# A change to a kernel

A Trainium2 kernel in raw Bass. Each change is traced through the code before it is run; then its result is given, and at the end why.

## The inputs

From the reference program:

~~~python
D_MODEL = 1024
BATCH = 1
SEQ = 512
DEPTH = 2
DEC_BATCH = 8
DEC_SEQ = 1
PAST_LEN = 4096
PAGE_SIZE = 128
N_MIXERS = 2
N_S5 = (DEPTH + 1) // 2
N_HG = DEPTH // 2
S5_GROUP = 16
S5_GROUPS = D_MODEL // S5_GROUP
S5_STATE = 64
S5_DT_MIN = 0.001
S5_DT_MAX = 0.1
HG_DK = 128
HG_HEADS = D_MODEL // HG_DK
HG_DV = D_MODEL // HG_HEADS
HG_WIDTH = HG_HEADS * HG_DK
HG_CHUNK = 64
N_MEM = 256
MEM_HEADS = 4
MEM_HD = D_MODEL // MEM_HEADS
FFN_DIM = 2816
EPS = 1e-6
kernel_name = "hybrid_s5_hgrn2_macaron_memxattn_step"
~~~

The reference program's inputs, by name, type and shape:

~~~text
x_prompt: float32 [1, 512, 1024]
x_sample: float32 [8, 1, 1024]
mem_prompt: float32 [1, 256, 1024]
state_s5_re: float32 [1, 8, 64, 64]
state_s5_im: float32 [1, 8, 64, 64]
state_hgrn: float32 [1, 8, 8, 128, 128]
cache_mem_k: float32 [2, 8, 256, 4, 256]
cache_mem_v: float32 [2, 8, 256, 4, 256]
ffn1_norm: float32 [2, 1024]
ffn1_w_in: float32 [2, 1024, 5632]
ffn1_w_out: float32 [2, 2816, 1024]
mix_norm: float32 [2, 1024]
xattn_norm: float32 [2, 1024]
mem_norm: float32 [2, 1024]
xattn_w_q: float32 [2, 1024, 1024]
xattn_w_kv: float32 [2, 1024, 2048]
xattn_w_o: float32 [2, 1024, 1024]
ffn2_norm: float32 [2, 1024]
ffn2_w_in: float32 [2, 1024, 5632]
ffn2_w_out: float32 [2, 2816, 1024]
s5_a_re: float32 [1, 64, 64]
s5_a_im: float32 [1, 64, 64]
s5_log_dt: float32 [1, 64]
s5_b_re: float32 [1, 64, 64, 16]
s5_b_im: float32 [1, 64, 64, 16]
s5_c_re: float32 [1, 64, 16, 64]
s5_c_im: float32 [1, 64, 16, 64]
s5_d: float32 [1, 64, 16]
s5_w_glu: float32 [1, 1024, 2048]
hg_w_in: float32 [1, 1024, 4096]
hg_lb_logits: float32 [2, 1024]
hg_norm: float32 [1, 128]
hg_w_out: float32 [1, 1024, 1024]
final_norm: float32 [1024]
~~~

## The kernel

This version passes the check below. Parts that the changes do not touch are left out, as marked.

~~~python
import math
import numpy as np
import concourse.bass as bass
from concourse import mybir
F32 = mybir.dt.float32
F32R = mybir.dt.float32r
I32 = mybir.dt.int32
ALU = mybir.AluOpType
ACT = mybir.ActivationFunctionType
AX = mybir.AxisListType
P = 128
D = 1024
KD = D // P
SEQ = 512
NS = 8
NT = SEQ + NS
HT = NT // 2
HALVES = (slice(0, SEQ // 2), slice(SEQ // 2, NT))
DEPTH = 2
FFN = 2816
FH = FFN // P // 2
NM = 256
MH = 4
EPS = 1e-6
SG, SC, SP_, CS = 64, 16, 64, 8
NJ = SG // 2
NC = SEQ // CS
CB = 8
UC = NC + 2 * NS
YC = NC + NS
HH = 8
HC = 64
NHC = SEQ // HC
# ... lines 34 to 43 stand in the diff
    def link(self, ins):
        ins.then_inc(self.sem, 1)
        self.n += 1
        self.eng.wait_ge(self.sem, self.off + self.n)
    def loop(self, i, first, per):
        self.off = (i - first) * per
        self.start, self.per = self.n, per
    def done(self, turns):
        assert self.n == self.start + self.per, (self.n - self.start, self.per)
        self.n = self.start + self.per * turns
        self.off = 0
BLOCKS = [("ffn1", 0), ("s5", 0), ("xattn", 0), ("ffn2", 0), ("ffn1", 1), ("hgrn", 1), ("xattn", 1), ("ffn2", 1)]
GAIN_ROW = {"ffn1": V_FFN1, "s5": V_MIX, "hgrn": V_MIX, "xattn": V_XA, "ffn2": V_FFN2}
class Groups:
    def __init__(self, groups, filled, emptied, banks=4):
        self.groups, self.filled, self.emptied, self.banks = groups, filled, emptied, banks
    def before(self, q, engine):
        return sum(g[2] == engine for g in self.groups[:q])
    def reuse(self, eng, q):
        if q >= self.banks:
            owner = self.groups[q - self.banks][2]
            eng.wait_ge(self.emptied[owner], self.before(q - self.banks + 1, owner))
    def all_emptied(self, eng, q):
        for owner, semaphore in self.emptied.items():
# ... lines 68 to 72 left out
    def first(self, what):
        return next(q for q, g in enumerate(self.groups) if g[0] == what)
    def at(self, what, a):
        return next(q for q, g in enumerate(self.groups) if g[:2] == (what, a))
    def after(self, what):
        return 1 + max(q for q, g in enumerate(self.groups) if g[0] == what)
def streams():
    out = []
    for block, layer in BLOCKS:
# ... lines 82 to 84 left out
        elif block == "s5":
            out += [("glu", layer, 8, KD)]
        elif block == "hgrn":
            out += [("hg_in", layer, 2 * HH, KD), ("hg_out", layer, 4, KD)]
        else:
            out += [("xq", layer, 4, KD), ("xo", layer, 4, KD)]
    return out
LAST = {"ffn1": "ffn1_out1", "ffn2": "ffn2_out1", "s5": "glu", "hgrn": "hg_out", "xattn": "xo"}
FIRST = {"ffn1": "ffn1_in0", "ffn2": "ffn2_in0", "hgrn": "hg_in", "xattn": "xq"}
def trunk_kernel(nc, i_, o_):
    ST = streams()
    first_pair, at_pair = {}, 0
    for name, layer, pairs, _ in ST:
        first_pair[name, layer] = at_pair
# ... lines 99 to 102 left out
    norm_of = {(FIRST[b], l): r for r, (b, l) in enumerate(BLOCKS) if b in FIRST}
    norm_after = {(LAST[b], l): r + 1 for r, (b, l) in enumerate(BLOCKS)}
    split_norms = [r for r, (b, l) in enumerate(BLOCKS) if b in FIRST]
# ... lines 106 to 114 left out
    CH = FH * P * 4
# ... lines 116 to 127 left out
    raw = at("raw", [P, 2, FH, P], F32, o_raw)
    w_hi = at("w_hi", [P, 2, FH, P], F32R, o_wh)
    w_lo = at("w_lo", [P, 2, FH, P], F32R, o_wl)
    wf_hi = at("wf_hi", [P, 2, CH // 4], F32R, o_wh)
    wf_lo = at("wf_lo", [P, 2, CH // 4], F32R, o_wl)
# ... lines 133 to 135 left out
    HID = {pitch: [at(f"g{pitch}_{part}", [P, KD, pitch], F32R, o_hid + o)[:, :, 0:NT] for part, o in (("hi", 0), ("lo", G_LO))]
           for pitch in set(HID_PITCH.values())}
# ... lines 138 to 171 left out
    kv_raws, kv_his, kv_los = (raw, kvr1), (w_hi, kvh1), (w_lo, kvl1)
# ... lines 173 to 305 left out
    hi_ready = sem("hi_ready")
# ... lines 307 to 353 left out
    kv_raw = [sem("kv_raw0"), sem("kv_raw1")]
    kv_hi, kv_lo, kv_mm, kv_ev = sem("kv_hi"), sem("kv_lo"), sem("kv_mm"), sem("kv_ev")
    kv_tr, kv_ev2, kv_vout = sem("kv_tr"), sem("kv_ev2"), sem("kv_vout")
    kv_kout = [sem("kv_kout0"), sem("kv_kout1")]
    y_gained, y_tr, y_scale, y_out = sem("y_gained"), sem("y_tr"), sem("y_scale"), sem("y_out")
    y_evac = {"act": sem("y_evac_act"), "dve": sem("y_evac_dve")}
    def weights(n, i, j):
        name, layer, _, kt = ST[n]
        if name[:3] == "ffn" and name[4:7] == "_in":
            half = int(name[7])
            w, c = i_[f"ffn{name[3]}_w_in"][layer], (i + half * FH) * P + j * FFN
        elif name[:3] == "ffn":
            half = int(name[8])
            w = i_[f"ffn{name[3]}_w_out"][layer][half * FH * P:(half + 1) * FH * P, :]
            c = (2 * i + j) * P
        elif name == "glu":
            return i * P, i_["s5_w_glu"][0].rearrange("(k p) (a n) -> p k a n", p=P, a=2)[:, :, 1 - j, :]
        elif name == "hg_in":
            w, c = i_["hg_w_in"][0], i // 2 * P + (2 + j if i % 2 else 1 - j) * D
        elif name == "hg_out":
            w, c = i_["hg_w_out"][0], (2 * i + j) * P
        elif name == "xq":
            w, c = i_["xattn_w_q"][layer], (2 * i + j) * P
        else:
# ... lines 378 to 384 stand in the diff
        if unrolled(n):
            for i in range(pairs):
                body(p0 + i, i, i == 0, i == pairs - 1)
                if hook is not None:
                    hook(name, layer, i)
            return
        body(p0, 0, True, False)
        with eng.Fori(0, pairs - 2) as i:
            body(p0 + 1 + i, 1 + i, False, False)
        body(p0 + pairs - 1, pairs - 1, False, True)
    def chunk_after(n, j, last):
# ... lines 396 to 403 stand in the diff
    def hidden_tiles(n):
        return HID[HID_PITCH[ST[n][:2]]] if ST[n][:2] in HID_PITCH else (h_hi, h_lo)
    def hg_chunk(h, ahead):
        return number("hg_in", 1) if 2 * h + ahead < 2 * HH else number("hg_out", 1)
    def from_hidden(name):
        return FH if name[:3] == "ffn" and "_out" in name else KD if name in ("glu", "xo", "hg_out") else 0
    def hidden_before(n):
        return sum(from_hidden(s_[0]) for s_ in ST[:n])
    def number(name, layer=0):
        return next(n for n, s_ in enumerate(ST) if s_[:2] == (name, layer))
    def gate_base(n):
        per = {"ffn1_in0": FH, "ffn1_in1": FH, "ffn2_in0": FH, "ffn2_in1": FH, "hg_in": 2 * HH}
        return sum(per.get(s_[0], 0) for s_ in ST[:n])
    def is_in(name):
        return name[:3] == "ffn" and "_in" in name
    def is_out(name):
        return (name[:3] == "ffn" and "_out" in name) or name in ("xo", "hg_out")
    def wait(eng, semaphore, value):
        if isinstance(value, int) and value <= 0:
            return
        eng.wait_ge(semaphore, value)
    def kv_column(l, c):
        return i_["xattn_w_kv"][l].rearrange("(k p) n -> p k n", p=P)[:, :, c * P:(c + 1) * P]
    def kv_bank(c):
# ... lines 428 to 431 left out
    KV_STEP = {("ffn1_in0", 1, i): i - 1 for i in range(1, FH)}
    KV_STEP.update({("ffn1_in1", 1, i): FH - 1 + i for i in range(KV - FH + 1)})
    LB_DIFF, LB_EXP, LB = (("ffn1_in1", 1, i) for i in (7, 8, 9))
    KV_OPEN, KV_CLOSE = ("ffn1_in0", 1, 0), ("ffn1_in1", 1, KV - FH + 1)
# ... lines 436 to 482 left out
    PREP = {("ffn1_in0", 0, 0): (0, 4), ("ffn1_in0", 0, 2): (4, 9), ("ffn1_in0", 0, 3): (9, 10)}
    K_OUT = {}
    for a in range(8):
        PREP["ffn1_out0" if a < 4 else "ffn1_in1", 0, a if a < 4 else 2 * a - 7] = (len(made), len(made) + 3)
        K_OUT["ffn1_out0" if a < 2 else "ffn1_in1", 0, a + 2 if a < 2 else a - 2 if a < 4 else 2 * a - 5] = a
        made += [("F", 2 * a, "act"), ("F", 2 * a + 1, "act"), ("K", a, "act")]
    S5P = Groups(made, s5p_fill, s5p_void, banks=4)
    MEM_NORM = {("ffn1_in0", 0, 4 + v // 2, v % 2): v for v in range(3)}
    MEM_SPLIT = {("ffn1_in0", 0, 5 + (v + 1) // 2, (v + 1) % 2): (v // 4, KD // 4 * (v % 4)) for v in range(8)}
    MEM_PARK = {("ffn1_in0", 0, 8): 0, ("ffn1_in0", 0, 10): 1}
    SINES = ("ffn1_in0", 0, 5)
# ... lines 494 to 515 left out
    for q, (what, a, _) in enumerate(made):
# ... lines 517 to 537 left out
    s5_norm = next((r for r, (b, l) in enumerate(BLOCKS) if b == "s5"), None)
# ... lines 539 to 551 left out
    def table_part(eng, link, out, n, m, signs, j0, j1, tmp):
# ... lines 553 to 556 left out
        for e, sign in enumerate(signs):
# ... lines 558 to 561 left out
    with block:
        @block.sync
        def _(sp):
# ... lines 565 to 573 left out
            def early_caches(layer, i):
                if i == 0:
                    sp.wait_ge(chunk_done, 2 * first_pair["xq", layer] + 1)
# ... lines 577 to 582 left out
            def caches(layer):
                G, X = XAG[layer], xa[layer]
                sp.wait_ge(chunk_done, 2 * first_pair["xo", layer])
# ... lines 586 to 597 left out
            def s5_parameters():
                sp.dma_start(min_[:], i_["mem_prompt"][0].rearrange("(t p) d -> p t d", p=P)).then_inc(mem_loaded, 16)
                for q, name in enumerate(("s5_a_re", "s5_a_im")):
# ... lines 601 to 603 left out
            def s5_matrices(i):
                if i == 1:
                    for q, name in enumerate(("s5_c_re", "s5_c_im")):
# ... lines 607 to 614 left out
            def kv_memory(l):
                if l:
                    sp.wait_ge(chunk_done, 2 * first_pair["ffn2_in0", 0])
# ... lines 618 to 620 left out
                for u, t in enumerate((m_hi, m_lo)):
                    sp.dma_start(t[l][:].bitcast(F32), mem_split[l, u]).then_inc(mem_in[l], 16)
            def kv_load(l, c):
# ... lines 624 to 626 left out
                elif l == 0:
                    sp.wait_ge(lo_ready, 2 * first_pair["glu", 0] - 1 + c)
# ... lines 629 to 638 left out
            def s5_loads():
                sp.wait_ge(chunk_done, 2 * first_pair["ffn1_out1", 0])
                for part, name in enumerate(("state_s5_re", "state_s5_im")):
# ... lines 642 to 649 left out
                for half in range(2):
                    j_ = slice(half * NJ // 2, (half + 1) * NJ // 2)
                    for u, t in enumerate(wCS):
# ... lines 653 to 668 left out
                for kind, q in S5_ORDER:
                    if kind == "kv" and q + 4 < KV:
                        kv_load(0, q + 4)
                    elif kind == "kv" and q + 2 < KV:
                        sp.wait_ge(kv_lo, q + 3)
                        column, src = weights(number("glu"), 0, q + 4 - KV)
                        sp.dma_start(raw[:, q + 4 - KV, 0:KD, :], src[:, :, bass.ds(column, P)])\
# ... lines 676 to 683 left out
            def s5_states_out():
# ... lines 685 to 690 left out
                for q, name in enumerate(("s5_re_s", "s5_im_s")):
# ... lines 692 to 699 left out
            def sample_states_in(h):
# ... lines 701 to 703 left out
                elif h == 0:
                    sp.wait_ge(chunk_done, 2 * first_pair["hg_in", 1])
# ... lines 706 to 708 left out
            def hook(name, layer, i):
# ... lines 710 to 735 left out
                if KV_STEP.get(at_, 0) >= 1 and KV_STEP[at_] + 1 < KV:
                    kv_load(1, KV_STEP[at_] + 1)
            def stream(n):
                def body(p, i, first, last):
                    if first and ST[n][0] == "glu":
# ... lines 741 to 743 left out
                    for j in range(2):
                        column, src = weights(n, i, j)
                        wait(sp, lo_ready, 2 * p + j - 1)
                        sp.dma_start(raw[:, j, 0:ST[n][3], :], src[:, :, bass.ds(column, P)])\
                            .then_inc(raw_arrived[j], 16)
                        if first and j == 1 and ST[n][:2] == ("ffn1_in0", 0) and s5_norm is not None:
                            s5_parameters()
                        if ST[n][:2] == ("ffn1_in0", 0) and (i, j) in ((1, 1), (3, 1), (4, 1)) and s5_norm is not None:
                            s5_matrices(i)
                        if first and j == 0 and ST[n][0] == "xo":
                            caches(ST[n][1])
                        if first and j == 1 and ST[n][0] == "hg_out":
# ... lines 756 to 758 left out
                if ST[n][0] == "xq":
                    for i in range(ST[n][2]):
                        body(first_pair[ST[n][:2]] + i, i, i == 0, i == ST[n][2] - 1)
# ... lines 762 to 765 left out
                if ST[n][0] == "glu":
                    for i in range(ST[n][2]):
                        body(first_pair[ST[n][:2]] + i, i, i == 0, i == ST[n][2] - 1)
                    return
                if ST[n][0] == "hg_in":
                    for i in range(ST[n][2]):
                        body(first_pair[ST[n][:2]] + i, i, i == 0, i == ST[n][2] - 1)
# ... lines 773 to 791 left out
            if any(s_[0] == "hg_out" for s_ in ST):
                sp.wait_ge(hg["state_out"], 16 * HH)
        @block.gpsimd
        def _(pool):
# ... lines 796 to 810 left out
                else:
                    ins.then_inc(squares_done, 1)
            pool.wait_ge(squares_done, 1)
            pool.wait_ge(s5_rows, 48)
            step.link(pool.tensor_copy(prow[64:96, :].rearrange("j (g p) -> j g p", g=2),
                                       ldrow[64:96, :].unsqueeze(2).to_broadcast([32, 2, 64])))
            pool.nop().then_inc(s5_small, 1)
            S5P.all_emptied(pool, S5P.at("m", 3) + 1)
            step.link(pool.tensor_tensor(m_acc[:], mT[:, 0, :], mT[:, 0, :], ALU.mult))
            for m in range(1, KD):
                step.link(pool.tensor_tensor(m_sq[:], mT[:, m, :], mT[:, m, :], ALU.mult))
                ins = pool.tensor_tensor(m_acc[:], m_acc[:], m_sq[:], ALU.add)
                if m < KD - 1:
                    step.link(ins)
                else:
                    ins.then_inc(mem_squares, 1)
            def kv_low(l):
                for c in range(KV):
                    e, v = c % 2, KV * l + c
                    wait(pool, kv_lo, v)
                    pool.wait_ge(kv_hi, v + 1)
                    pool.tensor_tensor(kv_los[l][:, e, 0:KD, :], kv_raws[l][:, e, 0:KD, :],
                                       kv_his[l][:, e, 0:KD, :].bitcast(F32), ALU.subtract).then_inc(kv_lo, 1)
            def squares(n, r):
                one = ST[n][0] == "glu"
                pool.wait_ge(sums_done, r)
                def body(p, i, first, last):
                    if not first and not last:
                        step.loop(i, 1, 2 if one else 4)
                    for j in range(1 if one else 2):
                        m = i if one else 2 * i + j
                        pool.wait_ge(used[1 if one else j], p + 1)
                        if first and j == 0:
                            step.link(pool.tensor_tensor(acc[:], xT[:, 0, :], xT[:, 0, :], ALU.mult))
                            continue
                        if last and j == 1 and r in (s5_norm, NORMS - 1):
                            continue
                        step.link(pool.tensor_tensor(sqt[:], tile(xT, m), tile(xT, m), ALU.mult))
                        ins = pool.tensor_tensor(acc[:], acc[:], sqt[:], ALU.add)
                        if last and j == (0 if one or r in (s5_norm, NORMS - 1) else 1):
                            ins.then_inc(squares_done, 1)
                        else:
                            step.link(ins)
                    if not first and not last:
                        step.done(ST[n][2] - 2)
                over_pairs(pool, n, body)
            def attend(layer):
                pool.wait_ge(chunk_done, 2 * first_pair["xq", layer] + 1)
                pool.memset(pZ[:], 0.0).then_inc(xa[layer]["zeros"], 1)
            def fused(out, in0, scalar, in1, op0, op1):
                step.link(pool.tensor_scalar(bTmp[:, 0:NJ], in0, scalar, None, op0))
                step.link(pool.tensor_tensor(out, bTmp[:, 0:NJ], in1, op1))
            def expm1(x, k, r, q, s2, out_e, out_x):
                link = step.link
                link(pool.tensor_scalar(x, x, -87.0, 88.0, ALU.max, ALU.min))
                link(pool.tensor_scalar(k, x, 1.0 / math.log(2.0), 12582912.0, ALU.mult, ALU.add))
                link(pool.tensor_scalar(k, k, 12582912.0, None, ALU.subtract))
                fused(r, k, -0.693359375, x, ALU.mult, ALU.add)
                fused(r, k, 2.12194440e-4, r, ALU.mult, ALU.add)
                link(pool.tensor_scalar(q, r, 1.0 / 40320, None, ALU.mult))
                for f in (5040, 720, 120, 24, 6, 2, 1):
                    fused(q, q, 1.0 / f, r, ALU.add, ALU.mult)
                link(pool.tensor_scalar(smi[:], k, 127.0, 8388608.0, ALU.add, ALU.mult))
                two_k = smi[:].bitcast(F32)
                link(pool.tensor_tensor(q, q, two_k, ALU.mult))
                if out_x is not None:
                    link(pool.tensor_tensor(out_x, q, two_k, ALU.add))
                if out_e is not None:
                    fused(out_e, two_k, -1.0, q, ALU.add, ALU.add)
            def s5_discretize():
# ... lines 881 to 954 left out
            def rotations():
# ... lines 956 to 994 left out
                pool.wait_ge(chunk_done, 2 * first_pair["ffn1_out1", 0])
# ... lines 996 to 1001 left out
                pool.wait_ge(chunk_done, 2 * first_pair["ffn1_out1", 0] + 1)
# ... lines 1003 to 1008 left out
            def hgrn_constants():
                pool.wait_ge(chunk_done, 2 * first_pair["ffn1_out1", 1])
# ... lines 1011 to 1014 left out
                for u, level in enumerate(LEVELS):
# ... lines 1016 to 1033 left out
            def hg_in():
                for h in range(HH):
                    e = h % 2
                    pool.wait_ge(gated, 2 * h + 1)
                    for u, level in enumerate(LEVELS):
# ... lines 1039 to 1046 left out
                    pool.tensor_tensor(inQ[e][:], inQ[e][:], hgQ[e][:, 0:SEQ], ALU.mult).then_inc(hg["scaled_pool"], 1)
            for n in range(len(ST)):
                if ST[n][:2] == ("ffn1_in0", 0) and s5_norm is not None:
                    s5_discretize()
                if ST[n][:2] == ("ffn1_out1", 0):
                    rotations()
                    squares(n, norm_after[ST[n][:2]])
                    s5()
                    continue
                if ST[n][:2] == ("ffn1_out1", 1):
                    hgrn_constants()
                if ST[n][0] == "hg_in":
                    hg_in()
                if ST[n][0] == "xo":
                    attend(ST[n][1])
                if ST[n][:2] in norm_after:
                    squares(n, norm_after[ST[n][:2]])
                if ST[n][:2] == ("ffn1_in0", 1):
                    kv_low(1)
        @block.scalar
        def _(act):
            step = Chain(act, act_step)
            def split(p, j, n):
                if n is None:
# ... lines 1071 to 1077 stand in the diff
                               scale=1.0 / D).then_inc(root_done, 1)
            def gain_hi(m, row):
                act.activation(tile(a_hi, m), tile(xT, m), ACT.Copy,
                               scale=vec[:, bass.ds(row + m, 1)]).then_inc(a_hi_done, 1)
            for name, row in (("ffn1_norm", V_FFN1), ("mix_norm", V_MIX), ("xattn_norm", V_XA), ("mem_norm", V_MEM),
                              ("ffn2_norm", V_FFN2), ("hg_lb_logits", V_LB)):
                act.dma_start(vrows[row:row + 2 * KD, :], i_[name].rearrange("l (k p) -> (l k) p", p=P))\
                    .then_inc(vrows_loaded, 16)
            act.dma_start(vrows[V_FIN:V_FIN + KD, :], i_["final_norm"].rearrange("(k p) -> k p", p=P))\
                .then_inc(vrows_loaded, 16)
            act.dma_start(vrows[V_D:V_D + KD, :], i_["s5_d"][0].rearrange("(k g) c -> k (g c)", k=KD))\
                .then_inc(vrows_loaded, 16)
            act.dma_start(vrows[V_HG:V_HG + 1, :], i_["hg_norm"]).then_inc(vrows_loaded, 16)
            for t in range(4):
                act.wait_ge(in_tr, 2 * t + 2)
                act.activation(xT[:, KD // 2:KD, t * P:(t + 1) * P],
                               mis[:, (2 * t + 1) % 4, :].rearrange("p (k t) -> p k t", k=4), ACT.Copy)\
                    .then_inc(in_evac["act"], 1)
            act.wait_ge(consts_done, 4)
            act.wait_ge(vec_done, 1)
            act.wait_ge(in_evac["dve"], 5)
            act.wait_ge(in_evac["act"], 4)
            for m in range(KD):
                if m == 2:
                    split(0, 0, 0)
                gain_hi(m, NORM_ROW[0])
            for m, t in enumerate((t1, t2, t3, t4)):
                act.activation(t[:], xT[:, KD // 2 + m, :], ACT.Square).then_inc(squares_act, 1)
            def kv_split(l, c):
# ... lines 1107 to 1110 left out
                else:
                    act.wait_ge(chunk_done, 2 * first_pair["ffn2_in0", 0] if l else 2 * first_pair["glu", 0] - 1 + c)
                act.activation(kv_his[l][:, e, 0:KD, :], kv_raws[l][:, e, 0:KD, :], ACT.Copy).then_inc(kv_hi, 1)
            def kv_evacuate(l, c):
# ... lines 1115 to 1121 left out
                act.activation(dst, kv_bank(c)[:, 0:NM], ACT.Copy).then_inc(kv_ev, 1)
            def kv_tokens(l, c):
# ... lines 1124 to 1126 left out
                if c < KD:
# ... lines 1128 to 1130 left out
                    act.activation(kst[l][e][:], src, ACT.Copy).then_inc(kv_ev2, 1)
# ... lines 1132 to 1136 left out
                act.activation(vM[l][:, :, m * P:(m + 1) * P], src, ACT.Copy).then_inc(kv_ev2, 1)
# ... lines 1138 to 1152 left out
            def prepare(first, end):
                G = S5P
                for q, (what, a, owner) in list(enumerate(G.groups))[first:end]:
# ... lines 1156 to 1164 left out
                    elif what == "F":
                        act.activation(sTF[a // 8][:, a // 2 % 4, :, 2 * (a % 2):2 * (a % 2) + 2, :],
                                       bank.rearrange("p (j e n) -> p e j n", j=2, e=2), ACT.Copy)\
                            .then_inc(s5p_void["act"], 1)
                    else:
                        wait(act, s5_k_out, 16 * CS * a)
                        act.activation(sKst[:], bank[0:2 * SC, :].rearrange("p (j n) -> p j n", j=4), ACT.Copy)\
                            .then_inc(s5p_void["act"], 1)
            def memory(*at_):
                if at_ in MEM_SPLIT:
                    l, m0 = MEM_SPLIT[at_]
                    act.wait_ge(mem_normed, 2)
                    for m in range(m0, m0 + KD // 4):
                        g = V_MEM + KD * l + m
                        act.activation(mg_hi[l][:, m, :], mT[:, m, :], ACT.Copy, scale=vec[:, g:g + 1]).then_inc(mem_hi, 1)
# ... lines 1180 to 1195 left out
            def attend(layer):
                G, X = XAG[layer], xa[layer]
                x_hi, _ = hidden_tiles(number("xo", layer))
                for q, (what, a, owner) in enumerate(G.groups):
                    bank = xa_bank(q)
                    if what == "O":
# ... lines 1202 to 1205 left out
                        act.activation(x_hi[:, 2 * h + e, 0:SEQ], bank, ACT.Copy).then_inc(X["o_hi"], 1)
                    if what == "V":
                        act.wait_ge(X["fill"], q + 1)
                        act.activation(x_hi[:, 0:KD, SEQ:NT].rearrange("p (h d) b -> p h d b", d=2), rows_of(bank),
                                       ACT.Copy).then_inc(h_hi_done, KD)
                    if owner != "act":
                        continue
                    if what == "Q":
                        act.wait_ge(X["fill"], q + 1)
                        for f in range(2):
                            rows = slice(64 * f, 64 * f + NS)
                            ins = act.activation(qrow[rows, :], bank[rows, :], ACT.Copy)
# ... lines 1218 to 1228 left out
                    elif what == "P":
# ... lines 1230 to 1233 left out
                        act.activation(pT[:, h % 2, :, 256 * e:256 * e + 256],
                                       bank.rearrange("p (m t) -> p m t", m=2), ACT.Copy).then_inc(X["void"]["act"], 1)
# ... lines 1236 to 1243 left out
            def s5():
                G, p0 = S5G, first_pair["ffn1_out1", 0]
                act.wait_ge(s5_rot, 1)
                for f in range(7):
# ... lines 1248 to 1250 left out
                    act.activation(z[:, :, 0:NC], xT[:, f, 0:SEQ].rearrange("p (n s) -> p s n", s=CS), ACT.Copy, scale=gain)
                    act.activation(z[:, 0, NC:YC], xT[:, f, SEQ:NT], ACT.Copy, scale=gain)
                    act.activation(z[:, CS - 1, YC:UC], xT[:, f, SEQ:NT], ACT.Copy, scale=gain).then_inc(s5_packed, 1)
# ... lines 1254 to 1256 left out
                act.wait_ge(used[1], first_pair["glu", 0])
# ... lines 1258 to 1264 left out
                def hidden(tiles):
                    for k in tiles:
                        G.emptied_of(act, "y", (k, 1))
                        act.activation(hidden_tiles(number("glu"))[0][:, k, :], u32[:, k, :], ACT.Copy).then_inc(h_hi_done, 1)
                for kind, q in S5_ORDER:
                    if kind == "kv":
                        kv_step(0, q)
                        if q == KV - 1:
                            act.wait_ge(kv_mm, KV - 1)
                            split(first_pair["glu", 0], 0, number("glu"))
# ... lines 1275 to 1283 left out
                    if what == "X":
# ... lines 1285 to 1287 left out
                        for u in range(4):
                            ins = act.activation(dst[:, u], src[:, u], ACT.Copy, scale=scale[:, u:u + 1])
# ... lines 1290 to 1300 left out
                    elif what == "y":
# ... lines 1302 to 1307 left out
                        if e:
                            hidden({5: range(3), 6: range(3, 5), 7: range(5, KD)}.get(f, ()))
                        continue
                    act.activation(dst, src, ACT.Copy).then_inc(s5_void["act"], 1)
                    if (what, a) == ("FU", 15):
                        act.activation(spare, eps[:, 0:1], ACT.Gelu_apprx_tanh)
            def hg_in():
                G, x, p0 = HG, hidden_before(number("hg_out", 1)), first_pair["hg_in", 1]
                POOLS = 2 + len(LEVELS)
                for h in range(HH + 3):
# ... lines 1318 to 1320 left out
                    if 0 <= e < HH:
                        q = G.at("S", e)
                        act.wait_ge(hg["fill"], q + 1)
                        act.activation(sRow[:].rearrange("p a b -> p (a b)"), hg_bank(q)[:, 0:2 * P], ACT.Copy)\
                            .then_inc(hg["void_act"], 1)
                    if 0 <= g < HH:
                        for what, dst in (("V", vTok), ("K", kTok)):
                            q = G.at(what, g)
                            act.wait_ge(hg["fill"], q + 1)
                            act.activation(dst[:].rearrange("p a b -> p (a b)"), hg_bank(q), ACT.Copy)\
# ... lines 1331 to 1345 left out
                    if 0 <= d < HH:
                        G.emptied_of(act, "R", (d, 1))
                        act.activation(h_hi[:, d, :], hO[:, d, :], ACT.Copy).then_inc(h_hi_done, 1)
# ... lines 1349 to 1354 left out
                    if h < HH:
# ... lines 1356 to 1358 left out
                        act.activation(hgK[b][:], hgK[b][:], ACT.Copy, scale=lbv[:, 5, h:h + 1])
# ... lines 1360 to 1387 left out
                    if 0 <= g < HH:
                        act.wait_ge(rows_in[g % 2], 16 * (1 + g // 2 + 1))
                        for s_ in range(NS):
                            ins = act.activation(sS[g % 2][:, s_], sS[g % 2][:, s_], ACT.Copy, scale=fS[g % 2][:, s_:s_ + 1])
# ... lines 1392 to 1399 left out
                    if 0 <= g < HH:
                        for odd in range(2):
                            q = G.at("O", (g, odd))
                            act.wait_ge(hg["fill"], q + 1)
                            act.activation(hO[:, g, 0:SEQ].rearrange("p (t a c) -> p t a c", a=2, c=HC)[:, :, odd],
                                           hg_bank(q)[:, 0:SEQ // 2].rearrange("p (t c) -> p t c", c=HC), ACT.Copy)\
                                .then_inc(hg["void_act"], 1)
            def stream(n):
                name, layer, pairs, kt = ST[n]
                r, after, g0 = norm_of.get((name, layer)), gain_after.get((name, layer)), gate_base(n)
                def body(p, i, first, last):
                    for j in range(2):
                        if name == "glu" and first and j == 0:
                            act.wait_ge(kv_mm, KV)
                        if (j == 0 or not first or r is None) and not (name == "hg_out" and first and j == 0):
                            split(p + j, 1 - j, chunk_after(n, j, last))
                        if j == 0 and first and r is not None:
                            root(r)
                            split(p + 1, 0, chunk_after(n, 1, last))
# ... lines 1419 to 1421 left out
                        elif is_in(name):
                            act.wait_ge(used[1], p + 1)
                            act.activation(tile(h_hi, i), t3[:], ACT.Copy).then_inc(h_hi_done, 1)
                        if name == "glu" and j == 0:
# ... lines 1426 to 1432 left out
                        elif after is not None and j == 1:
                            if first and name == "glu":
# ... lines 1435 to 1437 left out
                        if unrolled(n) and j == 0:
                            memory(name, layer, i, 0)
                over_pairs(act, n, body, hook)
            for n in range(len(ST)):
                if ST[n][0] == "glu":
# ... lines 1443 to 1446 left out
                if ST[n][0] == "xo":
                    attend(ST[n][1])
                stream(n)
            p0 = first_pair["ffn2_out1", DEPTH - 1]
            act.wait_ge(chunk_done, 2 * p0)
            for m in range(KD):
                act.wait_ge(used[m % 2], p0 + m // 2 + 1)
                if m == KD - 1:
                    act.activation(t2[:], xT[:, m, :], ACT.Square).then_inc(y_gained, 1)
                act.activation(yG[:, m, :], xT[:, m, :], ACT.Copy, scale=vec[:, V_FIN + m:V_FIN + m + 1])\
                    .then_inc(y_gained, 1)
                if m == KD - 3:
                    act.activation(t1[:, 5:6], eps[:, 0:1], ACT.Sqrt)
            act.wait_ge(sums_done, NORMS)
            act.activation(t1[:, 0:4], mis[:, 0, 0:4], ACT.Sqrt, bias=eps[:, 0:1], scale=1.0 / D)
            act.activation(t1[0:NS, 4:5], mis[0:NS, 0, 4:5], ACT.Sqrt, bias=eps[0:NS, 0:1],
                           scale=1.0 / D).then_inc(root_done, 1)
            act.wait_ge(y_scale, 1)
            for t in range(5):
                rows = P if t < 4 else NS
                act.wait_ge(y_tr, y_order.index((t, 0)) + 1)
                dst = yout[:, t, 0:512] if t < 4 else ysout[:, 0:512]
                act.activation(dst, y_bank(t, 0)[0:rows, :], ACT.Copy, scale=rstd[0:rows, t:t + 1])\
                    .then_inc(y_evac["act"], 1)
        @block.vector
        def _(dve):
            step = Chain(dve, dve_step)
            def split(p, j, n):
# ... lines 1475 to 1481 stand in the diff
                dve.scalar_tensor_tensor(out=tile(a_lo, m), in0=tile(xT, m),
                                         scalar=vec[:, bass.ds(NORM_ROW[r] + m, 1)],
                                         in1=tile(a_hi, m).bitcast(F32), op0=ALU.mult,
                                         op1=ALU.subtract).then_inc(a_lo_done, 1)
            def reciprocal(r):
                dve.wait_ge(root_done, r + 1)
                step.link(dve.reciprocal(rstd[:], t1[:]))
            for t in range(4):
                dve.wait_ge(in_tr, 2 * t + 1)
                dve.tensor_copy(xT[:, 0:KD // 2, t * P:(t + 1) * P],
                                mis[:, 2 * t % 4, :].rearrange("p (k t) -> p k t", k=4)).then_inc(in_evac["dve"], 1)
            dve.wait_ge(vec_tr, 1)
            dve.tensor_copy(vec[:], lin[:, 0, 0, 0:NVEC]).then_inc(vec_done, 1)
            dve.wait_ge(in_tr, 9)
            dve.tensor_copy(xT[:, :, SEQ:NT], lin[:, 1, 0, 0:KD * NS].rearrange("p (k b) -> p k b", k=KD))\
                .then_inc(in_evac["dve"], 1)
            for m in range(KD):
                if m == 2:
                    split(0, 0, 0)
                gain_lo(m, 0)
            def attend(layer):
                G, X, link = XAG[layer], xa[layer], step.link
                x_hi, x_lo = hidden_tiles(number("xo", layer))
                dve.wait_ge(used[1], first_pair["xo", layer])
# ... lines 1506 to 1514 left out
                for q, (what, a, owner) in enumerate(G.groups):
# ... lines 1516 to 1551 left out
                    if what == "O":
                        h, e = a
                        dve.wait_ge(X["o_hi"], 2 * h + e + 1)
                        dve.tensor_tensor(x_lo[:, 2 * h + e, 0:SEQ], bank, x_hi[:, 2 * h + e, 0:SEQ].bitcast(F32),
# ... lines 1556 to 1561 left out
                    elif what == "V":
                        dve.wait_ge(h_hi_done, hidden_before(number("xo", layer)) + KD)
                        hi, lo = (t[:, 0:KD, SEQ:NT].rearrange("p (h d) b -> p h d b", d=2) for t in (x_hi, x_lo))
                        dve.tensor_tensor(lo, rows_of(bank), hi.bitcast(F32), ALU.subtract).then_inc(h_lo_done, KD)
            def prepare(first, end):
                G = S5P
                for q, (what, a, owner) in list(enumerate(G.groups))[first:end]:
# ... lines 1569 to 1596 left out
            def memory(*at_):
                if MEM_NORM.get(at_) == 0:
# ... lines 1599 to 1614 left out
            def s5():
# ... lines 1616 to 1618 left out
                dve.wait_ge(used[1], first_pair["glu", 0])
# ... lines 1620 to 1633 left out
                for q, (what, a, owner) in enumerate(G.groups):
# ... lines 1635 to 1642 left out
                    if (what, a) == ("Y", (7, 1)):
                        split(first_pair["glu", 0], 0, number("glu"))
# ... lines 1645 to 1670 left out
                h0 = hidden_before(number("glu"))
                x_hi, x_lo = hidden_tiles(number("glu"))
                for k in range(KD):
                    dve.wait_ge(h_hi_done, h0 + k + 1)
                    dve.tensor_tensor(x_lo[:, k, :], u32[:, k, :], x_hi[:, k, :].bitcast(F32), ALU.subtract)\
# ... lines 1676 to 1731 left out
            def hg_in():
                G, link, x, p0 = HG, step.link, hidden_before(number("hg_out", 1)), first_pair["hg_in", 1]
# ... lines 1734 to 1756 left out
                for h in range(HH + 3):
# ... lines 1758 to 1809 left out
                    if h < HH:
                        for u, level in enumerate(LEVELS):
# ... lines 1812 to 1869 left out
            def stream(n):
                name, layer, pairs, kt = ST[n]
                r, after, g0 = norm_of.get((name, layer)), gain_after.get((name, layer)), gate_base(n)
# ... lines 1873 to 1877 left out
                def body(p, i, first, last):
                    inner = not (first or last or unrolled(n))
                    if inner:
                        step.loop(i, 1, 1 if is_in(name) or name == "glu" else 0)
                    for j in range(2):
                        if (j == 0 or not first or r is None) and not (name == "hg_out" and first and j == 0):
                            split(p + j, 1 - j, chunk_after(n, j, last))
                        if j == 0 and first and r is not None:
                            reciprocal(r)
                            split(p + 1, 0, chunk_after(n, 1, last))
                        if name == "glu" and j == 0:
# ... lines 1889 to 1896 left out
                        elif is_in(name):
# ... lines 1898 to 1900 left out
                            if last:
                                hidden_lo(i)
                        elif name == "glu":
# ... lines 1904 to 1908 left out
                            if last and after is not None:
# ... lines 1910 to 1912 left out
                        else:
# ... lines 1914 to 1917 left out
                            if after is not None:
                                if not (first and j == 0):
                                    gain_lo(m - 1, after)
                                if last and j == 1:
                                    gain_lo(m, after)
                        if unrolled(n) and j == 0:
                            memory(name, layer, i, 0)
                    if inner:
                        step.done(pairs - 2)
                over_pairs(dve, n, body, hook)
            for n in range(len(ST)):
                if ST[n][0] == "glu":
# ... lines 1930 to 1933 left out
                if ST[n][0] == "xo":
# ... lines 1935 to 1947 left out
        def _(pe):
# ... lines 1949 to 1965 left out
            def first_sums():
                for owner, semaphore in in_evac.items():
                    pe.wait_ge(semaphore, 4)
                for u, t in enumerate((t1, t2, t3, t4, acc)):
# ... lines 1970 to 1977 left out
            def kv_multiply(l, c):
# ... lines 1979 to 1984 left out
                for u, (w, x) in enumerate(((kv_his[l], m_hi[l]), (kv_his[l], m_lo[l]), (kv_los[l], m_hi[l]))):
# ... lines 1986 to 2005 left out
            def prepare(first, end):
# ... lines 2007 to 2009 left out
                for q, (what, a, owner) in list(enumerate(G.groups))[first:end]:
# ... lines 2011 to 2058 left out
            def attend(layer):
                G, X = XAG[layer], xa[layer]
                for j in range(2):
                    pe.wait_ge(used[j], first_pair["xo", layer])
                pe.wait_ge(kv_ev, KV * (layer + 1))
                pe.wait_ge(kv_ev2, KV * (layer + 1))
                for q, (what, a, owner) in enumerate(G.groups):
# ... lines 2066 to 2128 left out
            def s5():
                G, last = S5G, None
# ... lines 2131 to 2139 left out
                for kind, q in S5_ORDER:
# ... lines 2141 to 2149 left out
                    if q in (2, 4):
                        pe.wait_ge(used[q // 2 - 1], first_pair["glu", 0])
# ... lines 2152 to 2197 left out
                    elif what == "Y":
                        u, g = a
                        if g:
                            ins = last
                        else:
                            pe.wait_ge(s5_scanned, 1 + u // 2)
                            G.reuse(pe, q + 1)
                            for t in (2 * u, 2 * u + 1):
                                pe.wait_ge(s5_tab_in[t % 3], 16 * 2 * (t // 3 + 1))
                                for v in range(2):
# ... lines 2208 to 2213 left out
                                    for e in range(2):
                                        for g in range(2):
                                            rows = slice(64 * g, 64 * g + 64)
                                            ins, last = last, pe.matmul(dst[g], sFH[rows, e, j, 0:YC],
# ... lines 2218 to 2229 left out
            def hg_group(what, a):
# ... lines 2231 to 2245 left out
                elif what == "V" or what == "K":
                    if what == "K":
                        pe.wait_ge(hg["scaled_pool"], (2 + len(LEVELS)) * a + 1 + len(LEVELS))
                    else:
                        pe.wait_ge(used[0], first_pair["hg_in", 1] + 2 * a + 2)
# ... lines 2251 to 2328 left out
            def hg_in(chunk):
                p0, x0 = first_pair["hg_in", 1], hidden_before(number("hg_out", 1))
                def projected(tiles, chunks=range(2)):
                    p = first_pair["hg_out", 1]
                    for j in chunks:
                        if tiles[0] == 0:
                            pe.wait_ge(lo_ready, 2 * p + j + 1)
                            wait(pe, used[j], p)
                        for half in range(2):
                            for k in tiles:
                                if half == 0:
                                    pe.wait_ge(h_lo_done, x0 + k + 1)
                                hi, lo = (chunk_tiles(t, number("hg_out", 1), j) for t in (wf_hi, wf_lo))
                                for u, (w, x) in enumerate(((hi, h_hi), (hi, h_lo), (lo, h_hi))):
                                    ins = pe.matmul(half_bank(j, half), w[:, k, :], x[:, k, HALVES[half]],
                                                    start=k == 0 and u == 0, stop=k == KD - 1 and u == 2)
                        if tiles[-1] == KD - 1:
# ... lines 2346 to 2366 left out
                    if h == HH:
                        projected(range(5), range(1, 2))
                    if mine:
                        hg_group("A", (g, len(LEVELS)))
                    if older:
                        hg_group("N", e)
                    if h < HH:
                        chunk(p + 1, 0, False)
                    if mine:
                        hg_increments(g)
                        hg_group("B", (g, 0))
                        hg_group("B", (g, 1))
                    if h < HH:
                        chunk(p + 1, 1, False)
                    if mine:
                        hg_outputs(g)
                    if older:
                        hg_roots(e)
                    if h == HH:
                        projected(range(5, 6))
                projected(range(6, KD))
                HG.all_emptied(pe, len(HG.groups))
            def stream(n):
                name, layer, pairs, kt = ST[n]
# ... lines 2391 to 2397 stand in the diff
                    r_in = next(norm_of[k_] for k_ in reversed([s_[:2] for s_ in ST[:n + 1]]) if k_ in norm_of)
# ... lines 2399 to 2405 stand in the diff
                            if u == 0:
                                pe.wait_ge(a_hi_done, k + 1)
                            if u == 2:
                                pe.wait_ge(a_lo_done, k + 1)
                            for half in range(2):
                                ins = pe.matmul(half_bank(0, half), w[:, k, :], x[:, k, HALVES[half]],
                                                start=k == 0 and u == 0, stop=k == kt - 1 and u == 2)
                    ins.then_inc(chunk_done, 1)
                    first_sums()
                def chunk(p, j, first):
# ... lines 2416 to 2421 stand in the diff
                        pe.wait_ge(hi_ready, 2 * p + j + 1)
                    wait(pe, used[j], p)
                    for ks in (range(kt - 1), range(kt - 1, kt)) if first else ():
                        for half in range(2):
# ... lines 2426 to 2436 stand in the diff
                                ins = pe.matmul(half_bank(j, half), w[:, k, :], x[:, k, HALVES[half]],
                                                start=k == 0 and u == 0, stop=k == kt - 1 and u == 2)
                    ins.then_inc(chunk_done, 1)
                    if first and r is not None:
                        sums(r)
                def body(p, i, first, last):
                    if name == "hg_out" and first:
                        return
                    for j in range(2):
                        chunk(p, j, first and j == 0)
                if name == "hg_in":
                    hg_in(chunk)
                else:
                    over_pairs(pe, n, body, hook)
            for n in range(len(ST)):
                if ST[n][0] == "glu":
                    s5()
                if ST[n][0] == "xo":
                    attend(ST[n][1])
                stream(n)
            def rows_out(t, tiles):
                cols = P if t < 4 else NS
                for m in tiles:
                    pe.wait_ge(y_gained, m + (2 if m == KD - 1 else 1))
# ... lines 2461 to 2470 left out
            for t in range(5):
                cols = slice(t * P, min((t + 1) * P, NT))
                for u, x in enumerate((acc, t2)):
# ... lines 2474 to 2508 left out
~~~

## The check

Each version is built for the chip and then run in the instruction-level simulator with its race detector on. The run must end, and the outputs must be finite and agree with the reference within bounds. A version can fail by a data race, a semaphore race, a deadlock, NaN or inf, wrong values, a read of memory that it has not written, or a refusal by the build. The simulator fills memory that was never written with NaN and refuses most reads of bytes that still belong to an earlier tile.

## Change 1, to the kernel above

~~~diff
--- before.py
+++ after.py
@@ -34,10 +34,10 @@
 LEVELS = (32, 16, 8)
 V_FFN1, V_MIX, V_XA, V_MEM, V_FFN2, V_FIN, V_D, V_LB, V_HG = 0, 16, 32, 48, 64, 80, 88, 96, 112
 NVEC = 113
-W_LAYOUT = {("glu", 0): (16, P), ("xo", 0): (0, P), ("xo", 1): (16, P + 16), ("hg_out", 1): (0, P + 8),
-            ("ffn2_in0", 0): (16, P + 8), ("ffn2_in1", 0): (0, P + 8), ("ffn1_in0", 1): (16, P),
-            ("ffn2_in0", 1): (8, P + 8), ("ffn2_in1", 1): (24, P + 8)}
-HID_PITCH = {("glu", 0): 544, ("xo", 0): 544, ("xo", 1): 528}
+W_LAYOUT = {("glu", 0): [(b // 4, P) for b in (64, 16, 32, 48, 80, 96, 112, 192)],
+            ("xo", 0): [(b // 4, P) for b in (64, 60, 68, 72)],
+            ("xo", 1): [(16, P + 32), (16, P + 16), (8, P + 32), (24, P + 32)]}
+HID_PITCH = {("glu", 0): 544, ("xo", 0): 544, ("xo", 1): 544}
 class Chain:
     def __init__(self, eng, sem):
         self.eng, self.sem, self.n, self.off = eng, sem, 0, 0
@@ -378,7 +378,7 @@
             w, c = i_["xattn_w_o"][layer], (2 * i + j) * P
         return c, w.rearrange("(k p) n -> p k n", p=P)
     def unrolled(n):
-        return ST[n][0] in ("ffn1_in0", "ffn1_in1") or ST[n][:2] == ("ffn1_out0", 0)
+        return ST[n][0] in ("ffn1_in0", "ffn1_in1", "glu", "xo") or ST[n][:2] == ("ffn1_out0", 0)
     def over_pairs(eng, n, body, hook=None):
         name, layer, pairs, _ = ST[n]
         p0 = first_pair[name, layer]
@@ -396,8 +396,8 @@
         if j == 0 or not last:
             return n
         return n + 1 if n + 1 < len(ST) and ST[n + 1][0] != "glu" else None
-    def chunk_tiles(t, n, j):
-        first, pitch = W_LAYOUT.get(ST[n][:2], (0, P))
+    def chunk_tiles(t, n, j, p=None):
+        first, pitch = W_LAYOUT[ST[n][:2]][p - first_pair[ST[n][:2]]] if ST[n][:2] in W_LAYOUT else (0, P)
         kt = ST[n][3]
         assert first + kt * pitch <= CH // 4
         return t[:, j, first:first + kt * pitch].rearrange("p (k c) -> p k c", c=pitch)[:, :, 0:P]
@@ -1071,7 +1071,7 @@
                     return
                 act.wait_ge(raw_arrived[j], 16 * (p + 1))
                 wait(act, chunk_done, 2 * p + j - 1)
-                act.activation(chunk_tiles(wf_hi, n, j), raw[:, j, 0:ST[n][3], :], ACT.Copy).then_inc(hi_ready, 1)
+                act.activation(chunk_tiles(wf_hi, n, j, p), raw[:, j, 0:ST[n][3], :], ACT.Copy).then_inc(hi_ready, 1)
             def root(r):
                 act.wait_ge(sums_done, r + 1)
                 act.activation(two(t1[:]), mis[:, 0:2, 0:HT], ACT.Sqrt, bias=eps[:, 0:1],
@@ -1475,7 +1475,7 @@
                 if n is None:
                     return
                 dve.wait_ge(hi_ready, 2 * p + j + 1)
-                dve.tensor_tensor(chunk_tiles(wf_lo, n, j), raw[:, j, 0:ST[n][3], :], chunk_tiles(wf_hi, n, j).bitcast(F32),
+                dve.tensor_tensor(chunk_tiles(wf_lo, n, j, p), raw[:, j, 0:ST[n][3], :], chunk_tiles(wf_hi, n, j, p).bitcast(F32),
                                   ALU.subtract).then_inc(lo_ready, 1)
             def gain_lo(m, r):
                 dve.wait_ge(a_hi_done, KD * split_norms.index(r) + m + 1)
@@ -2391,7 +2391,6 @@
                 r = norm_of.get((name, layer))
                 hidden = from_hidden(name)
                 x_hi, x_lo = hidden_tiles(n) if hidden else (a_hi, a_lo)
-                tiles = [[chunk_tiles(t, n, j) for t in (wf_hi, wf_lo)] for j in range(2)]
                 if hidden:
                     x_done, x0 = h_lo_done, hidden_before(n)
                 else:
@@ -2399,7 +2398,8 @@
                     x_done, x0 = a_lo_done, KD * split_norms.index(r_in)
                 def first_chunk():
                     pe.wait_ge(hi_ready, 1)
-                    for u, (w, x) in enumerate(((tiles[0][0], x_hi), (tiles[0][1], x_hi), (tiles[0][0], x_lo))):
+                    hi, lo = (chunk_tiles(t, n, 0) for t in (wf_hi, wf_lo))
+                    for u, (w, x) in enumerate(((hi, x_hi), (lo, x_hi), (hi, x_lo))):
                         if u == 1:
                             pe.wait_ge(lo_ready, 1)
                         for k in range(kt):
@@ -2416,6 +2416,7 @@
                     if first and r == 0:
                         first_chunk()
                         return
+                    hi, lo = (chunk_tiles(t, n, j, p) for t in (wf_hi, wf_lo))
                     if first:
                         pe.wait_ge(lo_ready, 2 * p + j + 1)
                     else:
@@ -2426,11 +2427,11 @@
                             for k in ks:
                                 if half == 0:
                                     pe.wait_ge(x_done, x0 + k + 1)
-                                for u, (w, x) in enumerate(((tiles[j][0], x_hi), (tiles[j][0], x_lo), (tiles[j][1], x_hi))):
+                                for u, (w, x) in enumerate(((hi, x_hi), (hi, x_lo), (lo, x_hi))):
                                     ins = pe.matmul(half_bank(j, half), w[:, k, :], x[:, k, HALVES[half]],
                                                     start=k == 0 and u == 0, stop=k == kt - 1 and u == 2)
                     for half in () if first else range(2):
-                        for u, (w, x) in enumerate(((tiles[j][0], x_hi), (tiles[j][0], x_lo), (tiles[j][1], x_hi))):
+                        for u, (w, x) in enumerate(((hi, x_hi), (hi, x_lo), (lo, x_hi))):
                             if u == 2 and half == 0:
                                 pe.wait_ge(lo_ready, 2 * p + j + 1)
                             for k in range(kt):
~~~

### Trace

1. The diff in order:
 - `W_LAYOUT` becomes one (first, pitch) entry per pair for glu/0, xo/0 and xo/1. Entries for hg_out, ffn2_in0, ffn2_in1 and ffn1_in0/1 go. `HID_PITCH` of xo/1 goes from 528 to 544.
 - `unrolled(n)` gains "glu" and "xo", which changes `over_pairs` for every engine that calls it.
 - `chunk_tiles` gains `p` and indexes the list by `p - first_pair`.
 - ScalarE `split` writes `wf_hi` through `p`, and VectorE `split` writes `wf_lo` through `p`.
 - TensorE: the `tiles` list goes. `first_chunk` builds its own tiles, and `chunk` builds `hi, lo` from `(n, j, p)`.

2. Bounds of the layouts. CH // 4 = FH * P = 11 * 128 = 1408 words. The glu firsts are 16, 4, 8, 12, 20, 24, 28 and 48 with pitch 128 and kt = 8, so the largest end is 48 + 1024 = 1072. For xo/0 the firsts are 16, 15, 17 and 18, ending at 1042 at most. For xo/1 the ends are 16 + 8 * 160 = 1296, 16 + 8 * 144 = 1168, 8 + 1280 = 1288 and 24 + 1280 = 1304. All are below 1408, so the assert holds. There are 8 entries for glu's 8 pairs and 4 for xo's 4 pairs, so no index runs off.

3. Do writer and reader of a chunk pick the same entry? At j = 0 the caller runs `split(p + j, 1 - j, chunk_after(n, j, last))`, which is `split(p, 1, n)`, and TensorE later runs `chunk(p, 1, ...)`: same p. At j = 1 it is `split(p + 1, 0, n)`, read by `chunk(p + 1, 0, ...)`. On the last pair `chunk_after` gives n + 1, and p + 1 is that stream's `first_pair`, so index 0. The first glu chunk comes from `split(first_pair["glu", 0], 0, number("glu"))`, also index 0. The views agree.

4. Callers without `p`. `projected` calls `chunk_tiles(t, number("hg_out", 1), j)`. hg_out has left `W_LAYOUT`, so both it and the splits get (0, P). `first_chunk` runs only for r == 0, which is ffn1_in0/0, also (0, P). No list is indexed with None.

5. Chunk buffer reuse with moved offsets. ScalarE's `wait(act, chunk_done, 2 * p + j - 1)` requires that the chunk that last used side j is multiplied. For p = first_pair + 1, j = 0 this is chunk_done >= 2p - 1, so chunk (p - 1, 0) is finished. VectorE follows through `hi_ready`. The wait covers the whole side, whatever the offset, so differing firsts add no overlap hazard between sides j, which are separate 1408-word rows.

6. `HID_PITCH` of xo/1: the tile g544 already exists for glu and xo/0, and its hi part spans 8 * 544 * 4 = 17408 bytes against 16896 for 528. What lies after it in layer 1 is decided by lines left out. Nothing printed shows a clash.

7. Who calls `over_pairs` with glu or xo, and does each body stand being called with plain integers for every i? VectorE's body has `inner = not (first or last or unrolled(n))`, so it skips `step.loop` and `step.done`. The printed parts of ScalarE's and TensorE's bodies contain no `step.loop`. The added `memory(name, layer, i, 0)` calls look up keys that name only ffn1 streams in the printed tables.

8. GpSimd's `squares(n, r)` also ends with `over_pairs(pool, n, body)`. It runs for glu, since `LAST["s5"]` is "glu" and `if ST[n][:2] in norm_after: squares(...)` is reached. Its body says:
 `if not first and not last: step.loop(i, 1, 2 if one else 4)` and at the end `if not first and not last: step.done(ST[n][2] - 2)`.
 There is no test of `unrolled(n)`. Before the change these lines were traced once, inside `eng.Fori(0, pairs - 2)`. Now they are traced for i = 1 to 6. Does the count still match?

9. Counts for glu (`one` true, pairs = 8), with N the pool chain's count after i = 0:
 - i = 1: `loop(1, 1, 2)` sets off = 0, start = N, per = 2. Two links wait for N + 1 and N + 2, and both are met. `done(6)` passes its assert (N + 2 == N + 2), then sets n = N + 12 and off = 0.
 - i = 2: `loop(2, 1, 2)` sets off = (2 - 1) * 2 = 2 and start = N + 12. The first `step.link` does then_inc, n becomes N + 13, and the wait is `wait_ge(sem, off + n)` = N + 15. The increments really made are N + 2 from before plus this one, N + 3.
 The wait asks for N + 15 where the semaphore holds N + 3.

10. Could something else raise it? The chain's increments come from instructions that the pool links itself, and the next one is behind this wait on the same engine. The printed code attaches no other increment to the chain. The assert in `done` does not catch it, because each trip compares n with its own start. The wait is never met.

11. xo has the same fault: pairs = 4, per = 4, turns = 2. After i = 1 the n is N + 8, and at i = 2 the first link waits for 4 + N + 9 = N + 13 with N + 5 reached. The run does not get that far.

12. Consequence: with the pool stopped in glu's pair 2, `squares_done` for the norm after s5 is never raised, so the next `sums(r)` and `root(r)`, which waits on `sums_done`, have no source. ScalarE, VectorE and TensorE stop behind them and the outputs are never finished.

13. Weighing. The weight views agree and stay in bounds. The possible clash from the wider xo/1 hidden tile lies in unprinted lines and comes later. The pool chain's overcount in the unrolled glu stream is certain on every schedule and comes first. The forecast is a hang: GpSimd waits for a chain value that its own later instructions would have to supply.

Verdict before the run: it deadlocks (chance of passing: 4 in 100).

### Result

The version deadlocked.

~~~text
DeadlockException: Deadlock detected!
simulate(): machine quiescent with 16 timeline(s) still parked — deadlock:
  Core 0: PL waits for an instruction of its own.
  The program has branches, so an instruction said to be still to come may never run.
  Core 0: PL is stuck at I-2371 (TensorTensor, kernel.py:849): pool_step (Sem120) is 361 and must be >= 373. PL I-2371 (TensorTensor, kernel.py:849) would add 1, but PL is stuck at it; 92 more instructions would add to it.
  Core 0: PE is stuck at I-14866 (Matmult, kernel.py:2056): squares_done (Sem112) is 2 and must be >= 3. PL I-2396 (TensorTensor, kernel.py:849) would add 1, but comes 15 instructions after I-2371, where PL is stuck; 6 more instructions would add to it.
  Core 0: DVE is stuck at I-6513 (Reciprocal, kernel.py:1488): root_done (Sem114) is 2 and must be >= 3. ACT I-3765 (Activation, kernel.py:1077) would add 1, but ACT is stuck at it; 6 more instructions would add to it.
  Core 0: SP is stuck at I-671 (DMACopy, kernel.py:747): lo_ready (Sem106) is 78 and must be 
~~~

## Trying a fix

Steps 8 to 10 found it. PL's pool_step is 361 where 373 is asked, and the gap of 12 is that between N + 3 and N + 15 in step 9. `squares` must skip `step.loop` and `step.done` where `unrolled(n)` holds, as VectorE's `inner` does; that also cures xo from step 11.

~~~diff
--- before.py
+++ after.py
@@ -836,5 +836,6 @@
                 pool.wait_ge(sums_done, r)
                 def body(p, i, first, last):
-                    if not first and not last:
+                    inner = not (first or last or unrolled(n))
+                    if inner:
                         step.loop(i, 1, 2 if one else 4)
                     for j in range(1 if one else 2):
@@ -852,5 +853,5 @@
                         else:
                             step.link(ins)
-                    if not first and not last:
+                    if inner:
                         step.done(ST[n][2] - 2)
                 over_pairs(pool, n, body)
~~~

With `off` left at 0, each unrolled pair adds its own links to `n`, so every chain wait asks for a count already supplied. Streams still inside `Fori` keep their arithmetic. The patch adds no increment and moves no buffer. What remains is what the hang hid: the moved weight views and the 544 pitch of xo/1 may meet neighbours placed by left-out lines, and left-out hooks now run for glu and xo. The fault itself should be gone, and a pass is likely. Chance of passing: 77 in 100.

The patched version passed the check.

The run confirms that the guard cures the fault: glu and xo both pass through `squares`, and the check ended clean; the patched version was not run on a chip. Nothing of the change is given up, and no wait is added. The forecast's doubts about moved views, the 544 pitch of xo/1 and the hooks rested on left-out lines; none of them made the check fail.

## Why change 1 failed

The rule comes from the code: `Chain.loop` and `Chain.done` assume a body emitted once and run `turns` times, `loop` puts the increments of the earlier turns into `off`, and `done` credits all turns at once with `self.n = self.start + self.per * turns`. A body that Python emits once per pair already counts each link in `n`, so it must leave both calls out or give them arguments under which they add nothing. Of the gap of 12, `done` makes 10 and `off` makes 2.

Before the change glu and xo ran under `Fori`, with one `loop` and one `done` per stream. ffn1_out0 of layer 0 was unrolled, but `squares` does not run for it.

A chip would hang too: the Trainium skill's page on debugging hangs names unsatisfiable semaphore waits as a cause.

The trace in hindsight. The forecast was right. Step 9 decided it, step 8 found the missing `unrolled(n)` test, and step 12 named `squares_done` as the value that would hold the other engines. Step 11's second fault, in xo, was not reached in the failing version; in the patched version the same `inner` guard covers xo. Step 6 rested on left-out lines; the patched version keeps pitch 544 for xo/1, so that doubt is settled for the check. Step 7 rested on the printed parts and tables, and the same pass settles it for the check.

To carry over. When a stream moves from a hardware loop to Python unrolling, check on every engine that uses the shared loop helper whether the per-loop semaphore bookkeeping is skipped or made to count one turn per emission; here an assert relative to its own start could not catch the overcount.
